# A change to a kernel

A Trainium2 kernel in raw Bass. Each change is traced through the code before it is run; then its result is given, and at the end why.

## The inputs

From the reference program:

~~~python
D_MODEL = 1024
BATCH = 1
SEQ = 1024
DEPTH = 1
GRID_W = 64
CTX_LEN = 256
MLA_HEADS = 8
QK_NOPE = 128
QK_ROPE = 64
V_DIM = 128
Q_LORA = 384
KV_LORA = 256
ROPE_BASE = 10000.0
ROPE_PAIRS = QK_ROPE // 4
Q_BLOCK = 128
ATTN_SCALE = (QK_NOPE + QK_ROPE) ** -0.5
MLA_WIDTH = MLA_HEADS * V_DIM
ML_HEADS = 4
ML_INNER = 1024
ML_HEAD_DIM = ML_INNER // ML_HEADS
QKV_BLOCK = 4
QKV_NBLK = ML_INNER // QKV_BLOCK
CONV_W = 5
CHUNK = 128
N_EXPERTS = 16
EXPERT_FF = 1024
CAP_FACTOR = 2
EPS = 1e-6
IN_SIZES = (Q_LORA, KV_LORA, QK_ROPE, ML_INNER, ML_INNER, D_MODEL, D_MODEL)
IN_DIM = Q_LORA + KV_LORA + QK_ROPE + 2 * ML_INNER + 2 * D_MODEL
DEPTH_2 = 2
D_MIX = D_MODEL
W_F = D_MIX // 4
W_ATT = D_MIX // 4
W_CONV = D_MIX // 4
W_POOL = D_MIX // 4
HEAD_DIM = 64
N_HEADS = W_ATT // HEAD_DIM
N_KV_HEADS = N_HEADS // 2
GQA = N_HEADS // N_KV_HEADS
KV_DIM = N_KV_HEADS * HEAD_DIM
ATT_SCALE = HEAD_DIM ** -0.5
ROPE_FREQS = HEAD_DIM // 4
ROPE_THETA = 10000.0
F_HEADS = 4
def setup_inputs(seed=0):
    out = dict(first_inputs(seed))
    for name, value in second_inputs(seed + 1).items():
        if name != "x":
            out[name + "_2"] = value
    return out
def setup_inputs(seed=0):
    import zlib
    import numpy as np
    out = dict(_drawn_inputs(seed))
    spreads = {}
    factors = {'ctx': 5.923,
     'c_ctx': 4.805,
     'b_mod': 3.984,
     'norm1': 8.0,
     'q_norm': 8.0,
     'w_uq': 4.228,
     'kv_norm': 8.0,
     'conv_b': 8.0,
     'ml_norm': 8.0,
     'ml_skip': 8.0,
     'norm2': 8.0,
     'final_norm': 2.93,
     'ctx_2': 8.0,
     'c_ctx_2': 6.458,
     'b_mod_2': 2.769,
     'q_gain_2': 23.506,
     'k_gain_2': 23.594,
     'conv_b_2': 42.648,
     'pool_scale_2': 10.571}
    for name, (base, spread) in spreads.items():
        noise = np.random.default_rng([zlib.crc32(name.encode()), seed]).standard_normal(out[name].shape)
        drawn = base * np.exp(spread * noise) if base else spread * noise
        out[name] = __import__('jax').numpy.asarray(drawn.astype(out[name].dtype))
    for name, factor in factors.items():
        out[name] = (out[name] * factor).astype(out[name].dtype)
    return out
~~~

## The kernel

This version passes the check below. Parts that the changes do not touch are left out, as marked.

~~~python
from contextlib import ExitStack
import numpy as np
import concourse.bass as bass
from concourse import mybir
F32 = mybir.dt.float32
FR = mybir.dt.float32r
I32 = mybir.dt.int32
U32 = mybir.dt.uint32
ALU = mybir.AluOpType
ACT = mybir.ActivationFunctionType
AX = mybir.AxisListType
ds = bass.ds
P = 128
BANK = 512
D = 1024
KD = D // P
N_LAT, N_CTX = 1024, 256
N_ALL = N_CTX + N_LAT
LT, CT = N_LAT // P, N_CTX // P
NT = LT + CT
EPS = 1e-6
# ... lines 22 to 31 left out
N_EXP, FF = 16, 1024
CAP = 2 * N_LAT // N_EXP
FT = FF // P
PA_NORM1, PA_QN, PA_KVN, PA_CB, PA_MLN, PA_SKIP, PA_CW, PA_BM = 0, 8, 11, 13, 21, 29, 37, 77
PB_C, PB_NORM, PB_PS, PB_CB, PB_CW, PB_QG, PB_KG = 0, 32, 48, 52, 56, 68, 70
D_IN2 = 2816
H2, KVH, HD = 4, 2, 64
ATT2_SCALE = HD ** -0.5
T_Q, T_K, T_V, T_ZA, T_UF, T_ZF, T_B, T_C, T_H, T_ZC, T_UP, T_ZP = 0, 2, 3, 4, 6, 8, 10, 12, 14, 16, 18, 20
def tables():
# ... lines 42 to 55 left out
    inv = (10000.0 ** (-np.arange(16, dtype=f) / f(16))).astype(f)
# ... lines 57 to 61 left out
    for n, name in ((N_LAT, "lat"), (N_CTX, "ctx")):
# ... lines 63 to 65 left out
        norm = 1.0 / np.sqrt(n * 64.0)
# ... lines 67 to 72 left out
        for i, w in enumerate((2, 4, 8, 16)):
            left, right = w // 2, w - 1 - w // 2
# ... lines 75 to 85 left out
class Phase(ExitStack):
# ... lines 87 to 89 left out
    def sb(self, name, shape, dt=F32, side=None):
        return self.enter_context(self.nc.sbuf_tensor(f"{self.tag}_{name}", shape, dt, side=side))
    def ps(self, name, shape, dt=F32):
        return self.enter_context(self.nc.psum_tensor(f"{self.tag}_{name}", shape, dt))
    def sem(self, name):
        self.sems.append(self.nc.alloc_semaphore(f"{self.tag}_{name}"))
        return self.sems[-1]
# ... lines 97 to 103 left out
        self.eng, self.sem, self.n, self.base = eng, sem, 0, 0
# ... lines 105 to 108 left out
def accumulate(nc, out, pairs):
    last = len(pairs) - 1
    for n, (lhsT, rhs) in enumerate(pairs):
        mm = nc.tensor.matmul(out, lhsT, rhs, start=n == 0, stop=n == last)
    return mm
def rows(ap):
    return ap.rearrange("(r p) -> r p", p=P)
def spread(ap, parts=P):
# ... lines 117 to 145 stand in the diff
                pool.memset(raw[:], 0.0).then_inc(zero, 1)
                pool.memset(g.ones[:], 1.0)
                pool.memset(g.pick[:], 0.0).then_inc(zero, 1)
                pool.wait_ge(zero, 2)
                pool.memset(g.pick[:, 32:33], 1.0).then_inc(picked, 1)
# ... lines 151 to 178 stand in the diff
                sp.dma_start(g.bg[:], spread(io["b_gate"])).then_inc(rest_in, 16)
                sp.wait_ge(scaled, 1)
                sp.dma_start(g.bd_dram.rearrange("t p q n -> p q t n"), bd[:]).then_inc(stored, 16)
                sp.wait_ge(stored, 16)
# ... lines 183 to 200 stand in the diff
                        pe.wait_ge(copied, n - 1)
                    for k in range(4):
# ... lines 203 to 208 stand in the diff
                    accumulate(nc, pw[:, t * 16:t * 16 + 16], [(bdt[:, q, t, :], wg[:, q * KD + t, :]) for q in (0, 1)])
# ... lines 210 to 228 stand in the diff
                        ins = dve.tensor_tensor(
                            bd[:, q, t, :].rearrange("p (n k) -> p n k", k=4),
# ... lines 231 to 248 stand in the diff
        x = ph.sb("x", [P, NT, D])[:] if scratch is None else \
            scratch[:, 0:NT * D].rearrange("p (t n) -> p t n", n=D)
        y = None if low is None else scratch[:, NT * D:(NT + 2) * D].rearrange("p (j k n) -> p j k n", j=2, k=KD)
# ... lines 252 to 258 stand in the diff
                 "high_done", "low_done")
        gain_done, squared, var_done, root_done, inv_done, xn_done, turned, out_a, out_b, high_done, low_done = (
            ph.sem(n) for n in names)
        def target(n, k):
            col = tiles[n][1]
            return hT[:, k, col:col + P] if low is None else y[:, n % 2, k, :]
# ... lines 265 to 271 stand in the diff
                    prefetch(sp)
            @block.scalar
            def _(act):
                def squares(m):
                    act.wait_ge(x_in[m], 16)
                    for n in (2 * m, 2 * m + 1):
                        ins = act.activation(junk[:, n % 2], x[:, n, :], ACT.Square, accum_out=total[:, n:n + 1])
# ... lines 279 to 295 stand in the diff
                        ins.then_inc(out_a, 1)
                        if low is not None:
                            act.wait_ge(out_a, n + 1)
                            act.wait_ge(out_b, n + 1)
                            col = tiles[n][1]
                            act.activation(hT[:, :, col:col + P], y[:, n % 2], ACT.Copy).then_inc(high_done, 1)
# ... lines 302 to 309 left out
            def _(dve):
                def scale_rows(m):
                    dve.wait_ge(squared, m + 1)
                    pair = slice(2 * m, 2 * m + 2)
                    dve.tensor_scalar(var[:, pair], total[:, pair], 1.0 / D, EPS, ALU.mult, ALU.add).then_inc(var_done, 1)
                    dve.wait_ge(root_done, m + 1)
                    dve.reciprocal(inv[:, pair], root[:, pair]).then_inc(inv_done, 1)
                    dve.wait_ge(inv_done, m + 1)
                    for n in (2 * m, 2 * m + 1):
                        dve.tensor_scalar(x[:, n, :], x[:, n, :], inv[:, n:n + 1], None, ALU.mult).then_inc(xn_done, 1)
                for s in range(2):
# ... lines 321 to 344 stand in the diff
                    for k in range(KD):
                        mm = pe.transpose(tp[:, n % SLOTS, k // 4, (k % 4) * P:(k % 4 + 1) * P],
                                          x[:, n, k * P:(k + 1) * P], g.ident[:])
                    mm.then_inc(turned, 1)
HALF_RING, HIGH_RING, QUARTERS = 4, 3, 3
PAD = TAPS // 2
W_PAD = N_ALL + 3 * PAD
OFF_CTX, OFF_LAT = PAD, 2 * PAD + N_CTX
def padded(c):
    return OFF_CTX + c * P if c < CT else OFF_LAT + (c - CT) * P
# ... lines 355 to 373 stand in the diff
    slot = m % HALF_RING
    if name == "kr":
        for side in range(2):
            sp.dma_start(g.raw[:, slot, :, side * ROPE:(side + 1) * ROPE], view[:, :, COL_KR:COL_KR + ROPE]
                         ).then_inc(g.raw_in[slot], 8 * 2)
    else:
        col = FIRST_COL[name] + t * P
        sp.dma_start(g.raw[:, slot], view[:, :, col:col + P]).then_inc(g.raw_in[slot], 16)
# ... lines 382 to 384 left out
def mod_source(io, n):
    src, at, _ = MOD_BLOCKS[n]
# ... lines 387 to 391 left out
def project_first(nc, g):
    io = g.io
    KH = KD // 2
    n_out = W_PAD - 2 * PAD
    with Phase(nc, "in") as ph:
        raw, raw_in = g.raw, g.raw_in
        wh, wl = ph.sb("wh", [P, HIGH_RING, KH, P], FR), ph.sb("wl", [P, HIGH_RING, KH, P], FR)
        ssq = ph.sb("ssq", [P, N_LAT])
        ssk = ph.sb("ssk", [P, N_ALL])
        sqt = ph.sb("sqt", [P, W_PAD])
        kr = ph.sb("kr", [P, N_ALL])
        xm = ph.sb("xm", [P, W_PAD])
        cv, xc = sqt, ssk
# ... lines 405 to 411 stand in the diff
        ps = ph.ps("ps", [P, 2, 3, BANK])
        ex = ph.ps("ex", [P, BANK])
        gacc = ph.ps("gacc", [P, BANK])
        freed = [ph.sem(f"freed{j}") for j in range(2)]
        w_got = [ph.sem(f"w_got{j}") for j in range(QUARTERS)]
        names = ("high", "low", "used", "ex_full", "ex_dve", "ex_act", "cs_in", "zeroed", "sq_taken", "sums_ready",
# ... lines 418 to 420 left out
        (high, low, used, ex_full, ex_dve, ex_act, cs_in, zeroed, sq_taken, sums_ready, root_ready, lat_done,
         kpe_ready, kpe_high, tap, conv_done, xc_done, gated, x_out, s1_done, s1_out, so_out, so_ready, bias_in, bias_used,
         quarter, mod_ready, row_out, row_ready, dve_step, gates_full, grow_ready, gt_full, mul_step) = (
            ph.sem(n) for n in names)
        chunks_of = lambda name: ALL_CHUNKS if name in ("kv", "kr", "xm") else LAT_CHUNKS
        n_tiles = len(FIRST)
# ... lines 427 to 433 stand in the diff
        def lat_of(i):
            return ps[:, i % 2, 0:2, :].rearrange("p c n -> p (c n)")
        def multiplied(eng, i):
            eng.wait_ge(used, 2 * i + 2)
        def evicted(eng, tile):
            eng.wait_ge(freed[AT[tile] % 2], AT[tile] // 2 + 1)
        with nc.Block() as block:
            @block.sync
            def _(sp):
# ... lines 443 to 455 left out
                at = 0
                for u in range(QUARTERS):
                    quarter_in(u)
                for i, (name, t) in enumerate(FIRST):
                    for m in (2 * i + HALF_RING, 2 * i + HALF_RING + 1):
# ... lines 461 to 467 stand in the diff
            def _(pool):
                pool.memset(bias[:], 0.0).then_inc(zeroed, 1)
                for a in (0, OFF_CTX + N_CTX, OFF_LAT + N_LAT):
                    pool.memset(xm[:, a:a + PAD], 0.0).then_inc(zeroed, 1)
# ... lines 472 to 486 left out
                for i, (name, t) in enumerate(FIRST):
# ... lines 488 to 496 left out
                    if name == "xm":
                        pool.wait_ge(xc_done, t + 1)
                        pool.dma_start(g.xm_dram[t], xm[:]).then_inc(x_out, 16)
                        pool.dma_start(g.xc_dram[t], xc[:]).then_inc(x_out, 16)
                for sem, n in ((s1_out, 16 * KD), (so_out, 16 * KD), (x_out, 32 * KD), (row_out, 32 * len(MOD_BLOCKS))):
                    pool.wait_ge(sem, n)
            @block.tensor
            def _(pe):
                def multiply(i):
# ... lines 506 to 508 left out
                    for h in range(2):
                        slot = (2 * i + h) % HIGH_RING
                        pe.wait_ge(low, 2 * i + h + 1)
# ... lines 512 to 521 left out
                def sum_squares(n):
# ... lines 523 to 526 left out
                    accumulate(nc, ex[:, 0:cn], [(g.ones[:], src)]).then_inc(ex_full, 1)
                def rotate(n):
                    c0, cn = LAT_CHUNKS[n]
                    pe.wait_ge(ex_dve, len(sums) + n)
                    accumulate(nc, ex[:, 0:cn], [(g.rot[:], kr[:, c0:c0 + cn])]).then_inc(ex_full, 1)
                def mod_rows(n):
                    pe.wait_ge(mod_ready, n + 1)
                    if n:
# ... lines 535 to 541 stand in the diff
                    for c, (c0, cn) in enumerate(ALL_CHUNKS):
                        a = padded(c0 // P)
                        out = gacc[32 * c:32 * c + 16, 0:cn]
# ... lines 545 to 575 left out
            def _(act):
                def high_part(m):
                    if m < 2 * n_tiles:
# ... lines 579 to 581 left out
                        act.activation(wh[:, m % HIGH_RING], raw[:, m % HALF_RING], ACT.Copy).then_inc(high, 1)
                def squares(i, m, dst):
                    if m:
                        act.wait_ge(sq_taken, m)
                    for cols, src in pieces(i):
                        act.activation(dst[:, cols.start - dst_at(m):cols.stop - dst_at(m)], src, ACT.Copy)
                    for cols, src in pieces(i):
                        ins = act.activation(sqt[:, cols], src, ACT.Square)
                    ins.then_inc(freed[i % 2], 1)
# ... lines 591 to 632 left out
                def roots():
                    act.wait_ge(sums_ready, 2)
                    act.activation(ssq[:], ssq[:], ACT.Sqrt).then_inc(root_ready, 1)
                    act.activation(ssk[:], ssk[:], ACT.Sqrt).then_inc(root_ready, 1)
# ... lines 637 to 639 left out
                def row(n):
                    act.wait_ge(ex_full, RMS_USES + n + 1)
                    if n:
                        act.wait_ge(row_out, 32 * n)
                    act.activation(mrow[:], ex[0:64, :], ACT.Copy).then_inc(ex_act, 1)
                    act.wait_ge(ex_act, n + 1)
                    col = mod_source(io, n)[2]
                    for s in range(2):
                        act.dma_start(g.modrow[s:s + 1, col:col + BANK], mrow[32 * s:32 * s + 1, :]).then_inc(row_out, 16)
                for m in range(HIGH_RING):
                    high_part(m)
                for i, (name, t) in enumerate(FIRST):
                    high_part(2 * i + HIGH_RING)
                    evict(i)
                    high_part(2 * i + HIGH_RING + 1)
                    if i >= 1 and FIRST[i - 1][0] == "xm":
# ... lines 656 to 662 stand in the diff
                            row(n)
                for n in range(len(MOD_BLOCKS)):
                    if block_at[n] >= n_tiles:
                        row(n)
                act.wait_ge(gated, KD)
                act.wait_ge(bias_used, len(MOD_BLOCKS))
# ... lines 669 to 671 left out
            def _(dve):
                step = Steps(dve, dve_step)
                mstep = Steps(dve, mul_step)
                def low_part(m):
                    if m < 2 * n_tiles:
                        dve.wait_ge(high, m + 1)
                        dve.tensor_tensor(wl[:, m % HIGH_RING], raw[:, m % HALF_RING], wh[:, m % HIGH_RING].bitcast(F32),
                                          ALU.subtract).then_inc(low, 1)
                def mod_quarter(u):
                    n, q = divmod(u, 4)
                    blk, conds = min(MOD_BLOCKS[n][0], 1), MOD_BLOCKS[n][2]
# ... lines 683 to 693 stand in the diff
                                                           bias[:] if q == 0 and k == 0 else a, ALU.mult, ALU.add)
                            mstep.n += 1
# ... lines 696 to 702 left out
                def variances(a, b):
                    for n in range(a, b):
                        q, (c0, cn) = sums[n]
                        dve.wait_ge(ex_full, n + 1)
# ... lines 707 to 723 left out
                def key_rope():
                    dve.wait_ge(cs_in, 32)
                    t1 = sqt[:, 0:N_LAT]
                    for n, (c0, cn) in enumerate(LAT_CHUNKS):
                        a = c0 - N_CTX
                        dve.wait_ge(ex_full, len(sums) + n + 1)
# ... lines 730 to 737 left out
                def conv(t):
# ... lines 739 to 741 left out
                    for tp in range(TAPS):
# ... lines 743 to 746 left out
                        else:
                            dve.wait_ge(tap, t * (TAPS - 1) + tp)
                            dve.scalar_tensor_tensor(cv[:, 0:n_out], src, cw, cv[:, 0:n_out], ALU.mult,
                                                     ALU.add).then_inc(tap if tp < TAPS - 1 else conv_done, 1)
                for m in range(HIGH_RING):
                    low_part(m)
                done = 0
                for i, (name, t) in enumerate(FIRST):
                    low_part(2 * i + HIGH_RING)
                    low_part(2 * i + HIGH_RING + 1)
                    if i == AT["kr", 0]:
                        variances(0, 2)
                    if i == AT["z", 0]:
                        variances(2, 5)
                    if i == AT["gml", 0]:
# ... lines 762 to 769 stand in the diff
                    for u in range(done, quarters_by(i)):
                        mod_quarter(u)
                    done = quarters_by(i)
# ... lines 773 to 780 left out
def attention(nc, g):
    io = g.io
    with Phase(nc, "att") as ph:
# ... lines 784 to 835 left out
        with nc.Block() as block:
# ... lines 837 to 855 left out
            def _(pool):
                def gate(head, j, first):
# ... lines 858 to 950 left out
            def _(act):
# ... lines 952 to 954 left out
                def exp(head, t):
                    act.wait_ge(bias_ready, head * LT + t + 1)
                    act.activation(p[:, t % 2, :], sc[:, t % 2].rearrange("p b n -> p (b n)")[:, 0:N_ALL], ACT.Exp,
                                   bias=st[:, t % 2, 1:2], scale=ATT_SCALE,
                                   accum_out=st[:, t % 2, 2:3]).then_inc(exped, 1)
# ... lines 960 to 1006 left out
            def _(dve):
# ... lines 1008 to 1022 left out
                def low(head, n, order, lo, hi):
# ... lines 1024 to 1060 left out
def gate_rows(nc, g):
    io = g.io
    with Phase(nc, "gro") as ph:
# ... lines 1064 to 1073 left out
        tp = ph.ps("tp", [P, 2, BANK])
        loaded, cleared, rev_done, cat_done = ph.sem("loaded"), ph.sem("cleared"), ph.sem("rev_done"), ph.sem("cat_done")
        turned, copied, dve_step, act_step = ph.sem("turned"), ph.sem("copied"), ph.sem("dve_step"), ph.sem("act_step")
# ... lines 1077 to 1180 left out
def mlstm(nc, g):
    io = g.io
    with Phase(nc, "mls") as ph:
        xc = ph.sb("xc", [P, 2, 2, N_ALL])
        xm = ph.sb("xm", [P, 2, 2, W_PAD])
# ... lines 1186 to 1204 left out
        S, H, U = sb_, hb, ub
# ... lines 1206 to 1234 left out
        with nc.Block() as block:
# ... lines 1236 to 1353 left out
            def _(dve):
# ... lines 1355 to 1357 left out
                with dve.Fori(0, ML_HEADS // 2) as i:
# ... lines 1359 to 1361 left out
                    for j in range(2):
# ... lines 1363 to 1369 left out
                        for u in range(NT):
# ... lines 1371 to 1393 left out
                            if u >= CT:
# ... lines 1395 to 1405 left out
                                for d in range(2):
                                    c = tile_of(u, d) - CT
                                    dst = g.hs[:, c, ds(head * DH, DH)]
                                    first = u - CT < LT // 2
# ... lines 1410 to 1417 left out
    io = g.io
# ... lines 1419 to 1424 left out
def readout(nc, g):
    io = g.io
    with Phase(nc, "rdo") as ph:
# ... lines 1428 to 1431 left out
        tp = ph.ps("tp", [P, 2, 2, BANK])
        names = ("squared", "var_done", "root_done", "inv_done", "scaled", "turned", "out", "skipped", "gated", "merged")
        squared, var_done, root_done, inv_done, scaled, turned, out, skipped, gated, merged = (ph.sem(n) for n in names)
# ... lines 1435 to 1493 left out
    io = g.io
# ... lines 1495 to 1499 left out
        junk = ph.sb("junk", [P, D])
        st = ph.sb("st", [P, 2, 8])
        pr = ph.sb("pr", [P, 2, N_EXP])
        acc = ph.ps("acc", [P, 2, 2, BANK])
        tp = ph.ps("tp", [P, 2, BANK])
        lg = ph.ps("lg", [P, BANK])
        at = ph.ps("at", [P, BANK])
        x_in = [ph.sem(f"x_in{j}") for j in range(2)]
        stored = [ph.sem(f"stored{j}") for j in range(2)]
        multiplied, x1_done, squared, var_done, root_done = (ph.sem(n) for n in (
            "multiplied", "x1_done", "squared", "var_done", "root_done"))
        h2_done, turned, h2t_done, logits, nmax, exped, aff, aff_t, aff_c, dve_step = (ph.sem(n) for n in (
            "h2_done", "turned", "h2t_done", "logits", "nmax", "exped", "aff", "aff_t", "aff_c", "dve_step"))
# ... lines 1513 to 1617 left out
UNITS = 12 * N_EXP
# ... lines 1619 to 1626 left out
    src = g.io[name][e].rearrange("(u k p) n -> u p k n", p=P, k=2)
# ... lines 1628 to 1634 left out
        zero = ph.sb("zero", [P, D])
        tp = ph.ps("tp", [P, BANK])
        dve_step, found, turned, cleared, stored = (ph.sem(n) for n in (
            "dve_step", "found", "turned", "cleared", "stored"))
# ... lines 1639 to 1671 left out
        raw, raw_in = g.raw, g.raw_in
# ... lines 1673 to 1679 left out
        gate_ps, up_ps, tp, dn = (ph.ps(n, [P, 2, BANK]) for n in ("gate", "up", "tp", "dn"))
# ... lines 1681 to 1891 left out
    io = g.io
# ... lines 1893 to 1896 left out
        junk = ph.sb("junk", [P, 2, D])
        st = ph.sb("st", [P, LT, 4])
        loaded = ph.sem("loaded")
        x_in = [ph.sem(f"x_in{n}") for n in range(LT)]
        names = ("x2_done", "squared", "var_done", "root_done", "out_done", "dve_step", "stored")
        x2_done, squared, var_done, root_done, out_done, dve_step, stored = (ph.sem(n) for n in names)
# ... lines 1903 to 1943 left out
ORDER = (T_Q, T_Q + 1, T_K, T_V, T_C, T_H, T_C + 1, T_H + 1, T_B, T_B + 1, T_ZC, T_ZC + 1, T_UP, T_UP + 1, T_ZP, T_ZP + 1,
         T_UF, T_UF + 1, T_ZA, T_ZA + 1, T_ZF, T_ZF + 1)
Q_AT, K_AT, V_AT, UF_AT, ZF_AT, ZA_AT, N_PARTS = 0, 2, 3, 4, 6, 8, 10
# ... lines 1947 to 1952 left out
def project_in(nc, g, l, last, streams):
    io = g.io
# ... lines 1955 to 1960 left out
    with Phase(nc, f"pr{l}") as ph:
        raw, raw_in = g.raw, g.raw_in
# ... lines 1963 to 1968 left out
        ps = ph.ps("ps", [P, 2, 3, BANK])
        ex = ph.ps("ex", [P, 2, BANK])
# ... lines 1971 to 1983 left out
        turned = {T_Q: 4, T_Q + 1: 6, T_K: 8}
# ... lines 1985 to 1993 left out
        with nc.Block() as block:
# ... lines 1995 to 2150 left out
            def _(dve):
# ... lines 2152 to 2210 left out
                def rope(tile):
                    at = K_AT if tile == T_K else Q_AT + tile - T_Q
# ... lines 2213 to 2286 left out
def attention_2(nc, g, l, last, prefetch):
    with Phase(nc, f"at{l}") as ph:
        raw = ph.sb("raw", [P, N_ALL])
# ... lines 2290 to 2295 left out
        total, inv = ph.sb("total", [P, 4]), ph.sb("inv", [P, 4])
# ... lines 2297 to 2303 left out
        scored, maxed, bias_ready, exped, inv_ready, raw_in, high, low, y_done, cleared, y_turned = (
# ... lines 2305 to 2321 left out
        with nc.Block() as block:
# ... lines 2323 to 2392 left out
            def _(act):
                def exp(n):
                    h, q0, keys = items[n]
                    act.wait_ge(bias_ready, n + 1)
                    act.activation(p[:, n % 2, 0:keys], sc[:, n % 2].rearrange("p b n -> p (b n)")[:, 0:keys], ACT.Exp,
                                   bias=st[:, n % 2, 1:2], scale=g.rq[:, q0 // P, h:h + 1],
                                   accum_out=total[:, n % 4:n % 4 + 1]).then_inc(exped, 1)
# ... lines 2400 to 2473 left out
def fourier(nc, g, l, streams):
    with Phase(nc, f"f{l}") as ph:
        turned = ph.sb("turned", [P, 2, 2, BANK])
# ... lines 2477 to 2625 left out
def project_out(nc, g, l, jobs):
    io = g.io
    with Phase(nc, f"po{l}") as ph:
        w = g.wo
        gate = ph.sb("gate", [P, 2, D])
        x = ph.sb("x", [P, 2, D])
        y = ph.sb("y", [P, 2, D])
        acc = ph.ps("acc", [P, 2, 2, BANK])
        loaded = ph.sem("loaded")
        x_in = [ph.sem(f"x_in{j}") for j in range(2)]
        stored = [ph.sem(f"stored{j}") for j in range(2)]
# ... lines 2637 to 2639 left out
        with nc.Block() as block:
# ... lines 2641 to 2667 left out
            def _(dve):
                dve.wait_ge(loaded, 32)
                for n, (_, _, s, _) in enumerate(tiles):
                    j = n % 2
                    dve.wait_ge(multiplied, n + 1)
                    if n >= 2:
                        dve.wait_ge(stored[j], 16 * (n // 2))
                    dve.tensor_tensor(y[:, j, :], acc[:, j].rearrange("p c n -> p (c n)"), gate[:, s, :],
                                      ALU.mult).then_inc(y_done, 1)
                    dve.wait_ge(x_in[j], 16 * (n // 2 + 1))
# ... lines 2678 to 2680 left out
    io = g.io
    for i, (name, _, n) in enumerate(reversed(streams)):
# ... lines 2683 to 2701 left out
                g.raw = pw.sb("raw", [P, HALF_RING, KD // 2, P])
# ... lines 2703 to 2727 left out
def program(nc, io, out):
    g = Shared()
    g.io, g.out = io, out
    with ExitStack() as whole:
        def sb(name, shape, stack=whole, dt=F32, tag="g", side=None):
            return stack.enter_context(nc.sbuf_tensor(f"{tag}_{name}", shape, dt, side=side))
        def dram(name, shape, dt=F32):
            return nc.dram_tensor("g_" + name, shape, dt).ap()
        g.ident, g.rev, g.ones, g.block64, g.rot = (sb(n, [P, P]) for n in ("ident", "rev", "ones", "block64", "rot"))
        g.causal = sb("causal", [P, 2, P])
        g.pa = sb("pa", [P, P])
        g.pb = sb("pb", [P, P])
        g.mod1 = sb("mod1", [P, 2, 16])
        g.c2 = sb("c2", [P, 2, KD, 2])
        g.pick = sb("pick", [P, 32 + P])
# ... lines 2743 to 2751 left out
        g.x1 = dram("x1", [N_LAT, D])
        g.h2 = dram("h2", [N_LAT, D])
        g.moe = dram("moe", [N_LAT, D])
# ... lines 2755 to 2760 stand in the diff
                g.gts = sb("gts", [P, NT, 16], first)
                with ExitStack() as att:
                    g.ql = sb("ql", [P, QL, N_LAT], att)
# ... lines 2764 to 2766 left out
                    with Phase(nc, "iw") as iw:
                        g.hT, g.hT_low = (iw.sb(n, [P, KD, N_ALL], FR) for n in ("h_high", "h_low"))
                        g.raw = iw.sb("raw", [P, HALF_RING, KD // 2, P])
                        g.raw_in = [iw.sem(f"raw_in{m}") for m in range(HALF_RING)]
# ... lines 2771 to 2781 stand in the diff
                    g.gidx = sb("gidx", [P, N_EXP], moe, U32, side="right")
                    g.yT = sb("yT", [P, HEADS, N_LAT], first, side="right")
                    attention(nc, g)
                g.cols = sb("cols", [P, ML_HEADS, NT, 6, 2], first)
# ... lines 2786 to 2796 left out
                g.raw = wts.sb("raw", [P, RING, 2, D])
# ... lines 2798 to 2815 left out
    arrays, io = {}, {}
    def give(name, a):
        arrays[f"in_{name}"] = a
        io[name] = nc.dram_tensor(f"in_{name}", a.shape, mybir.dt.from_np(a.dtype), kind="ExternalInput").ap()
# ... lines 2820 to 2828 left out
~~~

## The check

Each version is built for the chip and then run in the instruction-level simulator with its race detector on. The run must end, and the outputs must be finite and agree with the reference within bounds. A version can fail by a data race, a semaphore race, a deadlock, NaN or inf, wrong values, a read of memory that it has not written, or a refusal by the build. The simulator fills memory that was never written with NaN and refuses most reads of bytes that still belong to an earlier tile.

## Change 1, to the kernel above

~~~diff
--- before.py
+++ after.py
@@ -117,29 +117,39 @@
     return bass.AP(tensor=ap.tensor, offset=ap.offset, ap=[[0, parts]] + [list(x) for x in ap.ap])
 def modulation(nc, g):
     io = g.io
+    NB = 4
     with Phase(nc, "mod") as ph:
+        craw = ph.sb("craw", [32, P])
         raw = ph.sb("raw", [P, 2, P])
-        w = [ph.sb(f"w{j}", [P, KD, BANK]) for j in range(4)]
+        w = [ph.sb(f"w{j}", [P, KD, BANK]) for j in range(NB)]
         c4 = ph.sb("c4", [P, 4, KD])
         dense = ph.sb("dense", [P, 3, KD, 4])
         block4 = ph.sb("block4", [P, P])
         wg = ph.sb("wg", [P, 3 * KD, 16])
         bd = ph.sb("bd", [P, 3, KD, P])
         bdt = ph.sb("bdt", [P, 3, KD, P])
+        mrow = ph.sb("mrow", [2, NB * BANK])
+        junk = ph.sb("junk", [P, 2, D])
+        total, var, root, inv = (ph.sb(n, [P, NT]) for n in ("total", "var", "root", "inv"))
+        x = g.scratch[:, 0:NT * D].rearrange("p (t n) -> p t n", n=D)
         tp = ph.ps("tp", [P, 2, BANK])
         acc = ph.ps("acc", [P, BANK])
+        row = ph.ps("row", [P, 2, BANK])
         ps = ph.ps("ps", [P, 2, BANK])
         pw = ph.ps("pw", [P, BANK])
-        names = ("ident_in", "par_in", "par_t", "par_c", "zero", "act_c", "dve_c", "mod_full", "gate_in", "built", "turned",
-                 "copied", "folded", "scaled", "stored", "rest_in", "picked")
-        (ident_in, par_in, par_t, par_c, zero, act_c, dve_c, mod_full, gate_in, built, turned, copied, folded, scaled, stored,
-         rest_in, picked) = (ph.sem(n) for n in names)
-        w_in = [ph.sem(f"w_in{j}") for j in range(4)]
-        n_par = [0]
+        names = ("ident_in", "c_in", "par_in", "c_turned", "par_t", "par_c", "zero", "act_c", "dve_c", "row_full", "row_copied",
+                 "mod_full", "gate_in", "built", "turned", "copied", "folded", "scaled", "stored", "rest_in", "picked",
+                 "squared", "var_done", "root_done", "inv_done")
+        (ident_in, c_in, par_in, c_turned, par_t, par_c, zero, act_c, dve_c, row_full, row_copied, mod_full, gate_in, built,
+         turned, copied, folded, scaled, stored, rest_in, picked, squared, var_done, root_done, inv_done) = (
+            ph.sem(n) for n in names)
+        w_in = [ph.sem(f"w_in{j}") for j in range(NB)]
+        x_in = [ph.sem(f"x_in{n}") for n in range(NT // 2)]
+        pairs = [(io["ctx"], t) for t in range(CT // 2)] + [(io["x"], t) for t in range(LT // 2)]
         first = [(io["norm1"], 8), (io["q_norm"], 3), (io["kv_norm"], 2), (io["conv_b"], 8), (io["ml_norm"], 8),
                  (io["ml_skip"], 8), (io["conv_w"], 40), (io["b_mod"][0:2 * D], 16)]
-        second = [(io["c"], 8), (io["c_ctx"], 8), (io["c_2"], 8), (io["c_ctx_2"], 8),
-                  (io["norm_g_2"], 16), (io["pool_scale_2"], 4), (io["conv_b_2"], 4), (io["conv_w_2"], 12)]
+        second = [(io["norm_g_2"], 16), (io["pool_scale_2"], 4), (io["conv_b_2"], 4), (io["conv_w_2"], 12)]
+        N_PAR = len(first) + len(second) + 8
         with nc.Block() as block:
             @block.gpsimd
             def _(pool):
@@ -151,28 +161,27 @@
             @block.sync
             def _(sp):
                 wv = io["w_mod"].rearrange("(k p) n -> p k n", p=P)
+                def block_in(j):
+                    sp.dma_start(w[j][:], wv[:, :, j * BANK:(j + 1) * BANK]).then_inc(w_in[j], 16)
+                def pair_in(n):
+                    src, t = pairs[n]
+                    sp.dma_start(x[:, 2 * n:2 * n + 2, :], src[2 * t * P:2 * (t + 1) * P, :].rearrange(
+                        "(t p) n -> p t n", p=P)).then_inc(x_in[n], 16)
+                for n, name in enumerate(("c", "c_ctx", "c_2", "c_ctx_2")):
+                    sp.dma_start(craw[n * KD:(n + 1) * KD, :], rows(io[name])).then_inc(c_in, 16)
                 sp.dma_start(g.ident[:], io["t_ident"]).then_inc(ident_in, 16)
-                sp.dma_start(w[0][:], wv[:, :, 0:BANK]).then_inc(w_in[0], 16)
-                sp.wait_ge(zero, 1)
-                for side, group in ((1, second), (0, first)):
-                    at = 0
-                    for ap, n in group:
-                        sp.dma_start(raw[at:at + n, side, :], rows(ap)).then_inc(par_in, 16)
-                        at += n
-                        n_par[0] += 1
-                    if side:
-                        for l in range(2):
-                            for half in (0, HD):
-                                for at, gain in ((PB_QG, io["q_gain_2"]), (PB_KG, io["k_gain_2"])):
-                                    sp.dma_start(raw[at + l:at + l + 1, 1, half:half + HD],
-                                                 gain[l:l + 1, :]).then_inc(par_in, 16)
-                                    n_par[0] += 1
-                        for j in range(1, 4):
-                            sp.dma_start(w[j][:], wv[:, :, j * BANK:(j + 1) * BANK]).then_inc(w_in[j], 16)
+                for j in range(2):
+                    block_in(j)
+                sp.dma_start(block4[:], io["t_block4"]).then_inc(gate_in, 16)
+                sp.dma_start(wg[:], io["w_gate"].rearrange("(t p) n -> p t n", p=P)).then_inc(gate_in, 16)
                 for q, name in enumerate(["w_qblk", "w_kblk", "w_vblk"]):
                     sp.dma_start(dense[:, q], io[name].rearrange("(t n) j k -> (n j) t k", t=KD)).then_inc(gate_in, 16)
-                sp.dma_start(block4[:], io["t_block4"]).then_inc(gate_in, 16)
-                sp.dma_start(wg[:], io["w_gate"].rearrange("(t p) n -> p t n", p=P)).then_inc(gate_in, 16)
+                pair_in(0)
+                block_in(2)
+                pair_in(1)
+                block_in(3)
+                for n in range(2, len(pairs)):
+                    pair_in(n)
                 for dst, name in ((g.rev, "rev"), (g.block64, "block64"), (g.rot, "rot")):
                     sp.dma_start(dst[:], io["t_" + name]).then_inc(rest_in, 16)
                 sp.dma_start(g.causal[:], io["t_causal"].rearrange("d s t -> s d t")).then_inc(rest_in, 16)
@@ -183,18 +192,27 @@
                 sp.wait_ge(rest_in, 80)
             @block.tensor
             def _(pe):
+                def product(j):
+                    pe.wait_ge(w_in[j], 16)
+                    if j >= 2:
+                        pe.wait_ge(row_copied, j - 1)
+                    accumulate(nc, row[0:2, j % 2, :], [(g.c2[:, 0, k, :], w[j][:, k, :]) for k in range(KD)]).then_inc(row_full, 1)
+                def columns(j):
+                    pe.wait_ge(row_copied, j + 1)
+                    for n in range(4):
+                        at = 4 * j + n
+                        mm = pe.transpose(acc[:, 2 * at:2 * at + 2], mrow[:, at * P:(at + 1) * P], g.ident[0:2, 0:2])
+                    return mm
                 pe.wait_ge(ident_in, 16)
-                pe.wait_ge(par_in, 16 * n_par[0])
+                pe.wait_ge(c_in, 64)
+                pe.transpose(tp[:, 0, 0:32], craw[:], g.ident[0:32, 0:32]).then_inc(c_turned, 1)
+                pe.wait_ge(dve_c, 4)
+                product(0)
+                pe.wait_ge(par_in, 16 * N_PAR)
                 for side in range(2):
-                    pe.transpose(tp[:, side, 0:P], raw[:, side, :], g.ident[:]).then_inc(par_t, 1)
-                pe.wait_ge(dve_c, 4)
-                for j in range(4):
-                    pe.wait_ge(w_in[j], 16)
-                    for n in range(4):
-                        at = 2 * (4 * j + n)
-                        mm = accumulate(nc, acc[:, at:at + 2], [(w[j][:, k, n * P:(n + 1) * P], g.c2[:, 0, k, :])
-                                                                for k in range(KD)])
-                mm.then_inc(mod_full, 1)
+                    pe.transpose(tp[:, 1, side * P:(side + 1) * P], raw[:, side, :], g.ident[:]).then_inc(par_t, 1)
+                product(1)
+                columns(0)
                 pe.wait_ge(built, 1)
                 for n in range(6):
                     if n >= 2:
@@ -203,6 +221,8 @@
                         q, t = divmod(4 * n + k, KD)
                         mm = pe.transpose(ps[:, n % 2, k * P:(k + 1) * P], bd[:, q, t, :], g.ident[:])
                     mm.then_inc(turned, 1)
+                product(2)
+                columns(1)
                 pe.wait_ge(copied, 6)
                 pe.wait_ge(gate_in, 80)
                 for t in range(KD):
@@ -210,19 +230,53 @@
                 for t in range(KD):
                     mm = accumulate(nc, pw[:, (KD + t) * 16:(KD + t) * 16 + 16], [(bdt[:, 2, t, :], wg[:, 2 * KD + t, :])])
                 mm.then_inc(folded, 1)
+                product(3)
+                columns(2)
+                columns(3).then_inc(mod_full, 1)
             @block.scalar
             def _(act):
-                act.wait_ge(par_c, 2)
-                act.activation(c4[:].rearrange("p a k -> p (a k)"), g.pb[:, PB_C:PB_C + 32], ACT.Silu).then_inc(act_c, 1)
+                def squares(m):
+                    act.wait_ge(x_in[m], 16)
+                    for n in (2 * m, 2 * m + 1):
+                        ins = act.activation(junk[:, n % 2], x[:, n, :], ACT.Square, accum_out=total[:, n:n + 1])
+                    ins.then_inc(squared, 1)
+                    act.wait_ge(var_done, m + 1)
+                    act.activation(root[:, 2 * m:2 * m + 2], var[:, 2 * m:2 * m + 2], ACT.Sqrt).then_inc(root_done, 1)
+                act.wait_ge(zero, 1)
+                for side, group, at in ((0, first, 0), (1, second, PB_NORM)):
+                    for ap, n in group:
+                        act.dma_start(raw[at:at + n, side, :], rows(ap)).then_inc(par_in, 16)
+                        at += n
+                for l in range(2):
+                    for half in (0, HD):
+                        for at, gain in ((PB_QG, io["q_gain_2"]), (PB_KG, io["k_gain_2"])):
+                            act.dma_start(raw[at + l:at + l + 1, 1, half:half + HD], gain[l:l + 1, :]).then_inc(par_in, 16)
+                act.wait_ge(c_turned, 1)
+                act.activation(c4[:].rearrange("p a k -> p (a k)"), tp[:, 0, 0:32], ACT.Silu).then_inc(act_c, 1)
+                for m in range(len(pairs)):
+                    squares(m)
             @block.vector
             def _(dve):
-                for side, dst in enumerate((g.pa, g.pb)):
-                    dve.wait_ge(par_t, side + 1)
-                    dve.tensor_copy(dst[:], tp[:, side, 0:P]).then_inc(par_c, 1)
+                def scale_rows(m):
+                    dve.wait_ge(squared, m + 1)
+                    pair = slice(2 * m, 2 * m + 2)
+                    dve.tensor_scalar(var[:, pair], total[:, pair], 1.0 / D, EPS, ALU.mult, ALU.add).then_inc(var_done, 1)
+                    dve.wait_ge(root_done, m + 1)
+                    dve.reciprocal(inv[:, pair], root[:, pair]).then_inc(inv_done, 1)
+                    dve.wait_ge(inv_done, m + 1)
+                    for n in (2 * m, 2 * m + 1):
+                        dve.tensor_scalar(x[:, n, :], x[:, n, :], inv[:, n:n + 1], None, ALU.mult)
+                def row_out(j):
+                    dve.wait_ge(row_full, j + 1)
+                    dve.tensor_copy(mrow[:, j * BANK:(j + 1) * BANK], row[0:2, j % 2, :]).then_inc(row_copied, 1)
                 dve.wait_ge(act_c, 1)
                 for blk in range(2):
                     for s in range(2):
                         dve.tensor_copy(g.c2[:, blk, :, s], c4[:, 2 * blk + s, :]).then_inc(dve_c, 1)
+                row_out(0)
+                for side, dst in enumerate((g.pa, g.pb)):
+                    dve.wait_ge(par_t, side + 1)
+                    dve.tensor_copy(dst[:], tp[:, 1, side * P:(side + 1) * P]).then_inc(par_c, 1)
                 dve.wait_ge(gate_in, 80)
                 for q in range(3):
                     for t in range(KD):
@@ -231,18 +285,28 @@
                             dense[:, q, t:t + 1, :].to_broadcast([P, 32, 4]),
                             block4[:].rearrange("p (n k) -> p n k", k=4), ALU.mult)
                 ins.then_inc(built, 1)
-                dve.wait_ge(mod_full, 1)
-                av = acc[:, 0:32].rearrange("p (n s) -> p n s", s=2)
-                for s in range(2):
-                    dve.tensor_tensor(g.mod1[:, s, :], av[:, :, s], g.pa[:, PA_BM:PA_BM + 16], ALU.add)
+                row_out(1)
                 for n in range(6):
                     dve.wait_ge(turned, n + 1)
                     dve.tensor_copy(bdt[:].rearrange("p q t n -> p (q t n)")[:, n * BANK:(n + 1) * BANK],
                                     ps[:, n % 2, :]).then_inc(copied, 1)
                 dve.tensor_scalar(bd[:, 1], bd[:, 1], DH ** -0.5, None, ALU.mult).then_inc(scaled, 1)
+                scale_rows(0)
+                row_out(2)
+                scale_rows(1)
                 dve.wait_ge(folded, 1)
                 dve.tensor_copy(g.wg2[:].rearrange("p t n -> p (t n)"), pw[:, 0:32 * KD])
-def normed_transposed(nc, g, tag, segments, norm, mod, at_shift, at_scale, hT, low=None, scratch=None, prefetch=None):
+                scale_rows(2)
+                row_out(3)
+                scale_rows(3)
+                dve.wait_ge(par_c, 2)
+                dve.wait_ge(mod_full, 1)
+                av = acc[:, 0:32].rearrange("p (n s) -> p n s", s=2)
+                for s in range(2):
+                    dve.tensor_tensor(g.mod1[:, s, :], av[:, :, s], g.pa[:, PA_BM:PA_BM + 16], ALU.add)
+                scale_rows(4)
+def normed_transposed(nc, g, tag, segments, norm, mod, at_shift, at_scale, hT, low=None, scratch=None, prefetch=None,
+                      normed=False):
     with Phase(nc, tag) as ph:
         tiles = [(s, col + t * P) for _, pairs, s, col in segments for t in range(2 * pairs)]
         pairs = [(src, t) for src, n, _, _ in segments for t in range(n)]
@@ -252,7 +316,7 @@
         junk = ph.sb("junk", [P, 2, D])
         total, var, root, inv = (ph.sb(n, [P, NT]) for n in ("total", "var", "root", "inv"))
         gain = ph.sb("gain", [P, 2, KD])
-        SLOTS = 4
+        SLOTS, ACT_K = 4, 4
         tp = ph.ps("tp", [P, SLOTS, 2, BANK])
         x_in = [ph.sem(f"x_in{n}") for n in range(len(pairs))]
         names = ("gain_done", "squared", "var_done", "root_done", "inv_done", "xn_done", "turned", "out_a", "out_b",
@@ -265,7 +329,7 @@
         with nc.Block() as block:
             @block.sync
             def _(sp):
-                for n, (src, t) in enumerate(pairs):
+                for n, (src, t) in enumerate([] if normed else pairs):
                     sp.dma_start(x[:, 2 * n:2 * n + 2, :], src[2 * t * P:2 * (t + 1) * P, :].rearrange(
                         "(t p) n -> p t n", p=P)).then_inc(x_in[n], 16)
                 if prefetch is not None:
@@ -279,17 +343,18 @@
                     ins.then_inc(squared, 1)
                     act.wait_ge(var_done, m + 1)
                     act.activation(root[:, 2 * m:2 * m + 2], var[:, 2 * m:2 * m + 2], ACT.Sqrt).then_inc(root_done, 1)
-                squares(0)
+                if not normed:
+                    squares(0)
                 act.wait_ge(gain_done, 2)
                 for m in range(len(pairs)):
-                    if m + 1 < len(pairs):
+                    if m + 1 < len(pairs) and not normed:
                         squares(m + 1)
                     for n in (2 * m, 2 * m + 1):
                         s = tiles[n][0]
                         act.wait_ge(turned, n + 1)
                         if low is not None and n >= 2:
                             act.wait_ge(low_done, n - 1)
-                        for k in range(4):
+                        for k in range(ACT_K):
                             ins = act.activation(target(n, k), tp[:, n % SLOTS, 0, k * P:(k + 1) * P], ACT.Identity,
                                                  bias=mod[:, s, at_shift + k:at_shift + k + 1],
                                                  scale=gain[:, s, k:k + 1])
@@ -321,24 +386,26 @@
                     dve.scalar_tensor_tensor(gain[:, s, :], mod[:, s, at_scale:at_scale + KD], 1.0, norm,
                                              ALU.add, ALU.mult).then_inc(gain_done, 1)
                 dve.wait_ge(gain_done, 2)
-                scale_rows(0)
+                if not normed:
+                    scale_rows(0)
                 for m in range(len(pairs)):
-                    if m + 1 < len(pairs):
+                    if m + 1 < len(pairs) and not normed:
                         scale_rows(m + 1)
                     for n in (2 * m, 2 * m + 1):
                         s = tiles[n][0]
                         dve.wait_ge(turned, n + 1)
                         if low is not None and n >= 2:
                             dve.wait_ge(low_done, n - 1)
-                        for k in range(4, KD):
-                            ins = dve.tensor_scalar(target(n, k), tp[:, n % SLOTS, 1, (k - 4) * P:(k - 3) * P],
+                        for k in range(ACT_K, KD):
+                            ins = dve.tensor_scalar(target(n, k), tp[:, n % SLOTS, k // 4, k % 4 * P:(k % 4 + 1) * P],
                                                     gain[:, s, k:k + 1], mod[:, s, at_shift + k:at_shift + k + 1],
                                                     ALU.mult, ALU.add)
                         ins.then_inc(out_b, 1)
             @block.tensor
             def _(pe):
                 for n in range(len(tiles)):
-                    pe.wait_ge(xn_done, n + 1)
+                    if not normed:
+                        pe.wait_ge(xn_done, n + 1)
                     if n >= SLOTS:
                         pe.wait_ge(out_a, n - SLOTS + 1)
                         pe.wait_ge(out_b, n - SLOTS + 1)
@@ -355,19 +422,29 @@
 def first_order():
     order = [("q", m) for m in range(QL)] + [("kv", m) for m in range(KL)] + [("kr", 0)]
     gate = [(name, t) for t in range(KD) for name in ("z", "gml", "gmla")]
-    order += gate[0:3]
+    order += gate[0:4]
     for t in range(KD):
-        order += [("xm", t)] + gate[3 + 2 * t:5 + 2 * t]
-    return order + gate[3 + 2 * KD:]
+        order += [("xm", t)] + gate[4 + 2 * t:6 + 2 * t]
+    return order + gate[4 + 2 * KD:]
 FIRST = first_order()
 AT = {tile: i for i, tile in enumerate(FIRST)}
 FIRST_COL = {"q": 0, "kv": COL_KV, "xm": COL_XM, "z": COL_Z, "gml": COL_GML, "gmla": COL_GMLA}
 MOD_BLOCKS = [(0, n, (0,)) for n in range(4, 12)] + [(1, n, (0, 1)) for n in range(6)] + \
     [(2, n, (0, 1) if n < 4 else (0,)) for n in range(6)]
 N_QUARTERS = 4 * len(MOD_BLOCKS)
+def quarter_counts():
+    done, out = 0, []
+    for i, (name, _) in enumerate(FIRST):
+        if i < 4:
+            done += 2
+        elif i >= AT["xm", 0]:
+            done += 1 if name == "xm" else 4 if done < 26 or i >= len(FIRST) - 4 else 3
+        out.append(min(done, N_QUARTERS))
+    return out
+QUARTERS_BY = quarter_counts()
+assert QUARTERS_BY[-1] == N_QUARTERS
 def quarters_by(i):
-    n = min(8, 2 * (i + 1)) + sum(1 if FIRST[k][0] == "xm" else 3 for k in range(10, i + 1))
-    return N_QUARTERS if i == len(FIRST) - 1 else min(N_QUARTERS, n)
+    return QUARTERS_BY[i]
 def first_half(sp, g, m):
     name, t = FIRST[m // 2]
     view = g.io["w_in"].rearrange("(h k p) n -> h p k n", p=P, h=2)[m % 2]
@@ -405,7 +482,8 @@
         sz, sg, so = (ph.sb(n, [P, N_LAT]) for n in ("sz", "sg", "so"))
         cos, sin = ph.sb("cos", [P, N_LAT]), ph.sb("sin", [P, N_LAT])
         mw = ph.sb("mw", [P, QUARTERS, 2, BANK])
-        acc = ph.sb("acc", [P, 2, 2, BANK])
+        acc_tile = ph.sb("acc", [P, 2, 2, BANK])
+        accs = [acc_tile[:, 0], acc_tile[:, 1], ssq[:].rearrange("p (s n) -> p s n", s=2)]
         bias = ph.sb("bias", [P, BANK])
         mrow = ph.sb("mrow", [64, BANK])
         grow = bias[0:96, :]
@@ -427,7 +505,7 @@
         sums = [(0, c) for c in LAT_CHUNKS] + [(1, c) for c in ALL_CHUNKS]
         RMS_USES = len(sums) + len(LAT_CHUNKS)
         block_end = [next(i for i in range(n_tiles) if quarters_by(i) >= 4 * (n + 1)) for n in range(len(MOD_BLOCKS))]
-        block_at = [max(e + 1, AT["z", 0] + 4) for e in block_end]
+        block_at = [max(e + 2, AT["z", 0] + 5) for e in block_end]
         def pieces(i):
             ctx = [(slice(0, N_CTX), ps[:, i % 2, 2, 0:N_CTX])] if len(chunks_of(FIRST[i][0])) == 3 else []
             return ctx + [(slice(N_CTX, N_ALL), ps[:, i % 2, 0:2, :].rearrange("p c n -> p (c n)"))]
@@ -461,7 +539,7 @@
                         if m < 2 * n_tiles:
                             sp.wait_ge(low, m - HALF_RING + 1)
                             first_half(sp, g, m)
-                    for u in range(quarters_by(i - 1) if i else 0, quarters_by(i)):
+                    for u in range(quarters_by(i - 2) if i >= 2 else 0, quarters_by(i - 1) if i else 0):
                         if u + QUARTERS < N_QUARTERS:
                             quarter_in(u + QUARTERS)
             @block.gpsimd
@@ -535,7 +613,7 @@
                         pe.wait_ge(ex_act, n)
                     else:
                         pe.wait_ge(ex_dve, RMS_USES)
-                    accumulate(nc, ex[:], [(g.pick[:, 32 * (1 - s):32 * (1 - s) + P], acc[:, n % 2, s, :]) for s in MOD_BLOCKS[n][2]]).then_inc(
+                    accumulate(nc, ex[:], [(g.pick[:, 32 * (1 - s):32 * (1 - s) + P], accs[n % 3][:, s, :]) for s in MOD_BLOCKS[n][2]]).then_inc(
                         ex_full, 1)
                 def gates(t):
                     pe.wait_ge(xc_done, t + 1)
@@ -656,7 +734,7 @@
                         silu(FIRST[i - 1][1])
                     if i == AT["z", 0] + 1:
                         roots()
-                    if i == AT["xm", 0]:
+                    if i == AT["z", 1]:
                         key_high()
                     for n in range(len(MOD_BLOCKS)):
                         if block_at[n] == i:
@@ -683,11 +761,11 @@
                     dve.wait_ge(w_got[u % QUARTERS], 16 * (u // QUARTERS + 1))
                     if q == 0:
                         dve.wait_ge(bias_in, 16 * (n + 1))
-                        if n >= 2:
-                            dve.wait_ge(ex_full, RMS_USES + n - 1)
+                        if n >= 3:
+                            dve.wait_ge(ex_full, RMS_USES + n - 2)
                     for k in range(2):
                         for s in conds:
-                            a = acc[:, n % 2, s, :]
+                            a = accs[n % 3][:, s, :]
                             if len(conds) == 1 or s == 0:
                                 mstep.eng.wait_ge(mul_step, mstep.n) if mstep.n else None
                             ins = dve.scalar_tensor_tensor(a, mw[:, u % QUARTERS, k, :], g.c2[:, blk, 2 * q + k, s:s + 1],
@@ -762,8 +840,9 @@
                         key_rope()
                     if i == AT["gmla", 0]:
                         normalise_q()
+                    if i == AT["z", 1]:
                         normalise_kv()
-                    if i == AT["xm", 0] + 1:
+                    if i == AT["xm", 0]:
                         key_low()
                     if name == "xm":
                         conv(t)
@@ -2755,6 +2834,8 @@
         g.xa = dram("xa", [N_LAT, D])
         g.xb = dram("xb", [N_LAT, D])
         g.xcb = dram("xcb", [N_CTX, D])
+        scr = ExitStack()
+        g.scratch = sb("scratch", [P, (NT + 2) * D], scr, side="right")
         modulation(nc, g)
         with ExitStack() as moe:
             with ExitStack() as first:
@@ -2771,11 +2852,10 @@
                         def first_halves(sp):
                             for m in range(HALF_RING):
                                 first_half(sp, g, m)
-                        with ExitStack() as scr:
-                            scratch = sb("scratch", [P, (NT + 2) * D], scr)
+                        with scr:
                             normed_transposed(nc, g, "n1", [(io["ctx"], CT // 2, 1, 0), (io["x"], LT // 2, 0, N_CTX)],
-                                              g.pa[:, PA_NORM1:PA_NORM1 + KD], g.mod1, 0, KD, g.hT, g.hT_low, scratch,
-                                              prefetch=first_halves)
+                                              g.pa[:, PA_NORM1:PA_NORM1 + KD], g.mod1, 0, KD, g.hT, g.hT_low, g.scratch,
+                                              prefetch=first_halves, normed=True)
                         project_first(nc, g)
                     g.affT = sb("affT", [N_EXP, N_LAT], moe, side="right")
                     g.gval = sb("gval", [P, N_EXP], moe, side="right")
~~~

### Trace

1. Hunks in order.
 - `modulation` setup: new `craw`, `mrow`, `junk`, four stat tiles, `x` over `g.scratch`, PSUM `row`, new semaphores; `second` loses c rows, `N_PAR` counts parameter DMAs.
 - SP: c rows into `craw`, four w blocks, five x pairs; parameter DMAs move to ACT.
 - PE: `product(j)` into `row[0:2, j % 2]`, `columns(j)` into `acc`; both parameter transposes go into `tp[:, 1]`.
 - ACT/DVE: Silu from `tp[:, 0, 0:32]`, `squares`, `scale_rows`, `row_out`.
 - `normed_transposed`: `normed` skips loads and scaling; `ACT_K`.
 - `first_order`, `QUARTERS_BY`: new tile order and counts.
 - `project_first`: third accumulator over `ssq`, `block_at` e+2, later `quarter_in`, `key_high`, `normalise_kv`, `key_low` moved.
 - `program`: `scratch` allocated early on the right, closed after n1.

2. PSUM and SBUF space. `tp` 2 + `acc` 1 + `row` 2 + `ps` 2 + `pw` 1 = 8 banks, exactly the PSUM. SBUF in this phase: w 64 KiB, bd and bdt 24, junk 8, mrow 8, scratch 48, small tiles a few: about 160 KiB plus globals of several KiB, below 208. In n1 the same 48 KiB merely changes side.

3. Are the parameter rows complete? `first` has 8 DMAs, `second` 4, the gains 2*2*2 = 8: `N_PAR` = 20, and PE waits 320. `second` starts at row 32 and spans 16+4+4+12 = 36 rows, to 68 = `PB_QG`. ACT waits `zero` 1 after the memset of `raw` before writing. `pb` columns 0..31 are now zeros; their printed reader, the Silu, now reads `tp`.

4. c path. Four DMAs fill `craw` rows 0..31; PE waits `c_in` 64. The transpose gives [128, 32] in tp bank 0; ACT waits `c_turned` 1, and `c4` keeps the order c, c_ctx, c_2, c_ctx_2. DVE writes `g.c2`, `dve_c` reaches 4, PE proceeds. No later write to bank 0. Shapes are legal: lhsT [128,2], rhs [128,512], output [2,512].

5. Row path. `product(0)` writes row bank 0, `row_out(0)` waits `row_full` 1. `product(2)` reuses bank 0 after `row_copied` >= 1; `product(3)` reuses bank 1 after >= 2. `columns(3)` reads `mrow` after `row_copied` >= 4. Output column 2*at+s matches `av[:, n, s]`. DVE touches `acc` only after `mod_full`, so that bank is clean.

6. Parameter transposes. PE: `pe.transpose(tp[:, 1, side * P:(side + 1) * P], raw[:, side, :], g.ident[:]).then_inc(par_t, 1)` for side 0 then 1, with no wait between. DVE: `dve.wait_ge(par_t, side + 1)` then a copy from `tp[:, 1, ...]`. With `par_t` = 1 DVE may read columns 0..127 of bank 1 while PE writes columns 128..255 of the same bank, on the same four quadrants. Before, the sides were in banks 0 and 1. Is there another order? DVE comes from `row_out(0)`, which waits `row_full` 1, an increment before both transposes. PE's side 1 transpose waits nothing after side 0. So nothing orders the first copy against the second transpose. The Trainium skill's PSUM page says that two engines on one bank and quadrant collide even at disjoint columns, and that PSUM must be guarded by bank, not address. This stands as a finding. On likely timing `row_out(0)` occupies DVE during the transposes if parameters landed early, so actual overlap depends on DMA arrival.

7. Deadlock in modulation. DVE `row_out(1)` needs `product(1)`, which PE issues before `built`. `scale_rows(0)` needs `squares(0)`; ACT needs `x_in[0]`, issued by SP without waits. `row_out(2)` needs `product(2)`, before `copied` 6. `folded` precedes `product(3)`; `row_out(3)` follows `folded`; `mod_full` follows `row_copied` 4. No cycle.

8. x scaling. ACT waits `x_in[m]`; DVE waits `squared` m+1, then scales in place. `var`, `root` and `inv` handoffs carry semaphores. The x scaling of `scale_rows(4)` has no increment, and n1's PE reads x without a wait; the readers are in a later Block, as is the reader of `g.mod1`. `dve.tensor_scalar(bd[:, 1]...)` follows `turned` 6, so PE has read bd.

9. n1 with `normed`. `k // 4` is 1 for k 4..7 and `k % 4 * P` gives 0..384: the same addresses as before. The prefetch still runs.

10. Quarter counts. FIRST has 6 + 4 + 8*3 + 4 = 38 tiles; xm 0 is i = 10. Counts: 8 at i=3, 9 at 10, 13, 17, 18, 22, 26 at 15, 27, 30, 33; 62 at 31, 65, 68, then 72, 76, 80 at 36. The assertion holds at 80.

11. Accumulator reuse. Block n >= 3 waits `RMS_USES + n - 2`, the product of block n-3. Block 3 starts at i=11 and needs mod_rows(0), `block_at` = 11; block 4 at 12 needs row 1 at 11; block 9 at 20 needs row 6 at 19; block 19 at 36 needs row 16 at 35. PE's tile 11 needs `low` 24, available before DVE's quarters of i=11. The placement of `mod_rows` in PE's loop is left out.

12. SP delay. At SP's iteration i, u runs over Q(i-2)..Q(i-1). With four quarters in DVE's iteration i-1 the last needs quarter_in from SP's iteration i, whose `low` waits reach 2i+2. DVE's low parts at the start of iteration i-1 bring `low` to 2i+3. No cycle; at i=37 the range ends at 80.

13. `ssq` as accumulator: first written by block 2 at quarter 8, i=10; `normalise_q` runs at i=8 on DVE. `normalise_kv` at 9 precedes conv(0), which writes `ssk`. `key_high` on ACT at 9 precedes `key_low` at 10. Their bodies are left out.

14. Right-side scratch closes before the printed right allocations. Lines 2764 to 2766 are left out.

15. Weighing. Everything but step 6 closes on printed lines. There the bank is shared by an unordered PE write and DVE read; addresses are disjoint, so detection rests on bank tracking. The forecast is a data race in `tp` bank 1 during modulation, with a pass possible if only bytes or actual overlap count.

Verdict before the run: it fails with a data race (chance of passing: 42 in 100).

### Result

The version failed with a data race.

~~~text
PsumBankConflict: PSUM bank conflict (core 0): DVE READ(mod_tp) and the earlier PE WRITE(mod_tp) both use PSUM bank 1, partitions 0-31, and nothing orders them: the earlier instruction is PE instruction #11 and engine DVE is only synchronized with PE instructions through #10.
Prior Instruction I-104 :  PE Matmult out=[dt.float32@mod_tp_set+640:[[1024, 128], [1, 128]]] in=[dt.float32@g_ident_set:[[128, 128], [1, 128]], dt.float32@mod_raw_set+128:[[256, 128], [1, 128]]] start_tensor_calc=True stop_tensor_calc=True is_transpose=True tile_size=(128, 128) tile_position=(0, 0)  update:S[mod_par_t]++1
Current Instruction I-269 : DVE TensorCopy wait:S[mod_par_t]>=1 out=[dt.float32@g_pa_set:[[128, 128], [1, 128]]] in=[dt.float32@mod_tp_set+512:[[1024, 128], [1, 128]]]  update:S[mod_par_c]++1
~~~

## Trying a fix

Step 6 found this fault. DVE's first `dve.tensor_copy` holds only `S[mod_par_t]>=1`, so it knows PE through #10; PE #11, the side 1 transpose at `mod_tp_set+640`, shares bank 1 with the read at +512. The first copy must wait for both transposes.

~~~diff
--- before.py
+++ after.py
@@ -276,5 +276,5 @@
                 row_out(0)
                 for side, dst in enumerate((g.pa, g.pb)):
-                    dve.wait_ge(par_t, side + 1)
+                    dve.wait_ge(par_t, 2)
                     dve.tensor_copy(dst[:], tp[:, 1, side * P:(side + 1) * P]).then_inc(par_c, 1)
                 dve.wait_ge(gate_in, 80)
~~~

Both copies now follow both transposes, and no later PE instruction writes `tp`. PE issues the transposes after `product(0)` and the parameter DMAs, needing nothing that DVE does after `row_out(0)`, so no cycle arises. No count or space total changes. `row` and `ps` are reused only behind `row_copied` and `copied`. The risk is a hidden second fault in `project_first`, where the third accumulator over `ssq` and the moved key steps rest partly on left-out lines. Chance of passing: 77 in 100.

The patched version passed the check.

The pass confirms that releasing both copies at `par_t` 2 closes the reported conflict and that nothing behind it fails in the simulator; the patched version was not run on a chip. The patch cures the fault. It gives up only the chance for DVE's copy into `g.pa` to overlap PE's side 1 transpose. The printed lines of `modulation` show no second place with this fault: `row` and `ps` are reused only behind their own waits, and DVE reads `acc` and `pw` only after `mod_full` and `folded`.

## Why change 1 failed

The rule comes from the message and the Trainium skill's PSUM page: two engines may not use one bank and quadrant without an order, even at disjoint columns.

In the passing kernel the same wait was sound because the target was `tp[:, side, 0:P]`, so each side had its own bank.

A chip can be harmed: the page reports `PSUM_COLLISION` and mostly wrong read data when the two accesses overlap, which depends on timing.

The trace in hindsight. The verdict was right, and step 6 decided it.

Two clauses are wrong, neither of them decisive. Step 13 says that `conv(0)` writes `ssk`, but the printed `conv` line writes `cv`, which `cv, xc = sqt, ssk` makes `sqt`; `ssk` is `xc`, and the line that writes it is left out. Step 15 says that everything but step 6 closes on printed lines, which steps 11, 13 and 14 themselves contradict. The recounts hold: 20 parameter DMAs and a wait of 320, eight PSUM banks, 38 tiles, 80 quarters at i = 36.

Step 15 left open whether disjoint columns would count; the message settles it, since the checker goes by bank and partitions. The patched version's pass shows that the deadlock, accumulator-reuse and quarter-delay doubts of steps 7 and 10 to 13 cause no failure in the simulator. Steps 11, 13 and 14 rested partly on left-out lines: the place of `mod_rows` in PE's loop, the normalise and key bodies, and lines 2764 to 2766.

To carry over. When a change packs PSUM regions that had separate banks into one bank, recheck each per-region semaphore wait: every access by one engine, read or write, must be ordered against every access by another engine to that bank and quadrant, not only against those to its own columns.
